# A change to a kernel

A Trainium2 kernel in Tile. Each change is traced through the code before it is run; then its result is given, and at the end why.

## The inputs

From the reference program:

~~~python
D_MODEL = 1024
BATCH = 1
SEQ = 512
DEPTH = 1
CTX_LEN = 256
GRID_W = 64
D_FF = 2816
N_MOD = 9
EPS = 1e-6
GDN_HEADS = D_MODEL // 128
GDN_HEAD_DIM = 128
GDN_WIDTH = GDN_HEADS * GDN_HEAD_DIM
CONV_K = 5
CHUNK = 64
POOL_WINDOWS = (2, 4, 8, 16)
POOL_GROUPS = len(POOL_WINDOWS)
POOL_WIDTH = D_MODEL // 2
POOL_GROUP_DIM = POOL_WIDTH // POOL_GROUPS
N_BRANCH = 2
QKV_END = 3 * GDN_WIDTH
AB_END = QKV_END + 4 * GDN_HEADS
GATE_END = AB_END + GDN_WIDTH
POOL_END = GATE_END + POOL_WIDTH
MIX_IN = POOL_END + N_BRANCH * D_MODEL
kernel_name = "hybrid_pool_gdn_macaron_dit"
_drawn_inputs = setup_inputs
def setup_inputs(seed: int = 0) -> dict:
    key = jax.random.key(seed)
    ks = jax.random.split(key, 24)
    f32 = jnp.float32
    def nrm(k, shape, fan_in):
        return jax.random.normal(k, shape, f32) * fan_in ** -0.5
    def gain(k, shape):
        return 1.0 + 0.02 * jax.random.normal(k, shape, f32)
    dt = jnp.exp(jax.random.uniform(ks[12], (DEPTH, 2, GDN_HEADS), f32, np.log(1e-3), np.log(1e-1)))
    return {
        "x": jax.random.normal(ks[0], (BATCH, SEQ, D_MODEL), f32),
        "c": jax.random.normal(ks[1], (BATCH, D_MODEL), f32),
        "ctx": jax.random.normal(ks[2], (BATCH, CTX_LEN, D_MODEL), f32),
        "c_ctx": jax.random.normal(ks[3], (D_MODEL,), f32),
        "w_ada": nrm(ks[4], (DEPTH, D_MODEL, N_MOD * D_MODEL), D_MODEL),
        "b_ada": 0.02 * jax.random.normal(ks[5], (DEPTH, N_MOD * D_MODEL), f32),
        "norm1_w": gain(ks[6], (DEPTH, D_MODEL)),
        "ffn1_w_in": nrm(ks[7], (DEPTH, D_MODEL, 2 * D_FF), D_MODEL),
        "ffn1_w_out": nrm(ks[8], (DEPTH, D_FF, D_MODEL), D_FF),
        "norm2_w": gain(ks[9], (DEPTH, D_MODEL)),
        "w_mix_in": nrm(ks[10], (DEPTH, D_MODEL, MIX_IN), D_MODEL),
        "conv_w": nrm(ks[11], (DEPTH, CONV_K, QKV_END), CONV_K),
        "a_log": jnp.log(jax.random.uniform(ks[13], (DEPTH, 2, GDN_HEADS), f32, 1.0, 16.0)),
        "dt_bias": dt + jnp.log(-jnp.expm1(-dt)),
        "gdn_norm_w": gain(ks[14], (DEPTH, GDN_HEAD_DIM)),
        "w_gdn_proj": nrm(ks[15], (DEPTH, GDN_WIDTH, D_MODEL), GDN_WIDTH),
        "pool_w": nrm(ks[16], (DEPTH, POOL_GROUPS, POOL_GROUP_DIM, POOL_GROUP_DIM), POOL_GROUP_DIM),
        "pool_scale": gain(ks[17], (DEPTH, POOL_WIDTH)),
        "w_pool_proj": nrm(ks[18], (DEPTH, POOL_WIDTH, D_MODEL), POOL_WIDTH),
        "w_mix_out": nrm(ks[19], (DEPTH, D_MODEL, D_MODEL), D_MODEL),
        "norm3_w": gain(ks[20], (DEPTH, D_MODEL)),
        "ffn2_w_in": nrm(ks[21], (DEPTH, D_MODEL, 2 * D_FF), D_MODEL),
        "ffn2_w_out": nrm(ks[22], (DEPTH, D_FF, D_MODEL), D_FF),
        "final_norm_w": gain(ks[23], (D_MODEL,)),
    }
def setup_inputs(seed=0):
    import zlib
    import numpy as np
    out = dict(_drawn_inputs(seed))
    spreads = {}
    factors = {'ctx': 4.516,
     'c_ctx': 4.424,
     'norm1_w': 6.365,
     'norm2_w': 5.582,
     'gdn_norm_w': 36.563,
     'pool_scale': 28.397,
     'norm3_w': 30.754,
     'final_norm_w': 8.107}
    for name, (base, spread) in spreads.items():
        noise = np.random.default_rng([zlib.crc32(name.encode()), seed]).standard_normal(out[name].shape)
        drawn = base * np.exp(spread * noise) if base else spread * noise
        out[name] = __import__('jax').numpy.asarray(drawn.astype(out[name].dtype))
    for name, factor in factors.items():
        out[name] = (out[name] * factor).astype(out[name].dtype)
    return out
~~~

## The kernel

This version passes the check below. Parts that the changes do not touch are left out, as marked.

~~~python
from contextlib import ExitStack
import numpy as np
import concourse.bass as bass
import concourse.tile as tile
from concourse import mybir
from concourse._compat import with_exitstack
F32 = mybir.dt.float32
F32R = mybir.dt.float32r
AF = mybir.ActivationFunctionType
ALU = mybir.AluOpType
AX = mybir.AxisListType
PSUM = bass.MemoryType.PSUM
DRAM = bass.MemoryType.DRAM
D = 1024
KT = 8
LAT = 512
CTX = 256
T = LAT + CTX
FF = 2816
NF = FF // 128
NP = NF // 2
EPS = 1e-6
QB = 8
AHEAD = 2
PAIRED = (0, 4, 1, 5, 2, 6, 3, 7)
G2 = ((0, 3), (3, 7), (7, 11))
WB = 4
H = 8
PARTS = {"lat": (0, LAT), "ctx": (LAT, CTX)}
BOTH = ("lat", "ctx")
ONLY = ("lat",)
R_BADA, R_N1, R_N2, R_N3, R_NF, R_PS, R_GN = 0, 72, 80, 88, 96, 104, 108
CHUNKS = ((4, 5, 0, 1, 2, 3), (5, 4, 3, 2, 1, 0))
C_TF, C_TB, C_SF, C_SB, C_CF, C_CB = range(6)
@with_exitstack
def layer_kernel(ctx, tc, a, out):
    nc = tc.nc
    act, dve, pool, pe, sp = nc.scalar, nc.vector, nc.gpsimd, nc.tensor, nc.sync
    base = ctx.enter_context(tc.tile_pool(name="base", bufs=1, reuse_waits="tile"))
    wp = ctx.enter_context(tc.tile_pool(name="wp", bufs=1, reuse_waits="tile"))
    ps = ctx.enter_context(tc.tile_pool(name="ps", bufs=8, space=PSUM))
    dr = ctx.enter_context(tc.tile_pool(name="dr", bufs=1, space=DRAM))
    def bank(tag="b"):
        return ps.tile([128, 512], F32, tag=tag, name=tag, bufs={"b": 4, "g": 2, "a": 2}[tag])
    turn = [0]
    def next_bank():
        turn[0] = (turn[0] + 1) % 4
        return bank("bgba"[turn[0]])
    xs_cm = tc.tile_pool(name="xs", bufs=1, reuse_waits="tile")
    xs = xs_cm.__enter__()
    hp_cm = tc.tile_pool(name="hp", bufs=1, side="right", reuse_waits="tile")
    hp = hp_cm.__enter__()
    hhi = hp.tile([128, KT, T], F32R, tag="hhi", name="hhi")
    hlo = hp.tile([128, KT, T], F32R, tag="hlo", name="hlo")
    bp_cm = tc.tile_pool(name="b12", bufs=1, side="right", reuse_waits="tile")
    bp = bp_cm.__enter__()
    cvec = bp.tile([16, 128], F32, name="cvec")
    sp.dma_start(out=cvec[0:8], in_=a["c"])
    sp.dma_start(out=cvec[8:16], in_=a["c_ctx"])
    ident = base.tile([128, 128], F32, name="ident")
    act.dma_start(out=ident, in_=a["consts"][0])
    xin_cm = tc.tile_pool(name="xin", bufs=1, reuse_waits="tile")
    xin = xin_cm.__enter__()
    tok = [xin.tile([128, D], F32, name=f"tok{i}") for i in range(6)]
    ssq = xs.tile([128, 6], F32, name="ssq")
    for i in range(6):
        src = a["x"][i * 128:(i + 1) * 128] if i < 4 else a["ctx"][(i - 4) * 128:(i - 3) * 128]
        sp.dma_start(out=tok[i], in_=src)
    ones = base.tile([128, 128], F32, name="ones")
    pool.memset(ones, 1.0)
    mhalf = base.tile([128, 32], F32, name="mhalf")
    pool.memset(mhalf, -0.5)
    sc = xs.tile([128, KT, 32], F32, name="sc")
    pool.memset(sc, 0.0)
    vb = bank("a")
    pe.transpose(vb[:, 0:16], cvec, ident[0:16, 0:16])
    for s in range(2):
        act.activation(out=sc[:, :, s], in_=vb[:, 8 * s:8 * s + 8], func=AF.Silu)
    rows = bp.tile([128, 2, 128], F32, name="rows")
    pool.memset(rows, 0.0)
    for r0, n, key in ((R_BADA, 72, "b_ada"), (R_N1, 8, "norm1_w"),
                       (R_N2, 8, "norm2_w"), (R_N3, 8, "norm3_w"), (R_NF, 8, "final_norm_w"),
                       (R_PS, 4, "pool_scale"), (R_GN, 1, "gdn_norm_w")):
        act.dma_start(out=rows[r0:r0 + n, 0, :], in_=a[key])
    act.dma_start(out=rows[0:120, 1, :], in_=a["conv_w"])
    vec = base.tile([128, 2, 128], F32, name="vec")
    vb = bank("a")
    pe.transpose(vb[:, 0:128], rows[:, 0, :], ident)
    pe.transpose(vb[:, 128:256], rows[:, 1, :], ident)
    dve.tensor_copy(out=vec.rearrange("p a b -> p (a b)"), in_=vb[:, 0:256])
    mods = base.tile([128, 72, 2], F32, name="mods")
    eff = base.tile([128, 4, KT, 2], F32, name="eff")
    def weights(src, k0, nk, c0, engs=(act, dve)):
        stg = wp.tile([128, KT, 128], F32, tag="stg", name="stg", bufs=2)
        sp.dma_start(out=stg[:, :nk], in_=src[k0 * 128:(k0 + nk) * 128, c0:c0 + 128].rearrange("(k p) m -> p k m", p=128))
        parts = [halves(stg[:, i:min(i + 4, nk)], *engs) for i in range(0, nk, 4)]
        return [(lambda k, e=e: parts[k // 4][e][:, k % 4]) for e in range(2)]
    def halves(w, first=act, second=dve):
        n = w.shape[1]
        hi = wp.tile([128, 4, 128], F32R, tag="whi", name="whi", bufs=WB)
        lo = wp.tile([128, 4, 128], F32R, tag="wlo", name="wlo", bufs=WB)
        (first.copy if first is act else first.tensor_copy)(out=hi[:, :n], in_=w)
        second.tensor_tensor(out=lo[:, :n], in0=w, in1=hi[:, :n], op=ALU.subtract)
        return hi[:, :n], lo[:, :n]
    def job(w, act_hi, act_lo, ks, parts, new=None):
        res = {p: (new or bank)() for p in parts}
        whi, wlo = w
        n = len(ks)
        for i, k in enumerate(ks):
            for j, (ww, hh) in enumerate(((whi, act_hi), (whi, act_lo), (wlo, act_hi))):
                for p in parts:
                    o, m = PARTS[p]
                    pe.matmul(res[p][:, :m], lhsT=ww(i), rhs=hh(k)[:, o:o + m],
                              start=(i == 0 and j == 0), stop=(i == n - 1 and j == 2))
        return res
    def ada(cts, tags="bb", room=None):
        for _ in ada_steps(cts, tags, room):
            pass
    def ada_steps(cts, tags="bb", room=None):
        b = bank(tags[0])
        for e, t in enumerate(cts):
            pl_, tag, bufs = room or (wp, "stg", 2)
            stg = pl_.tile([128, KT, 128], F32, tag=tag, name=tag, bufs=bufs)
            sp.dma_start(out=stg, in_=a["w_ada"][:, t * 128:(t + 1) * 128].rearrange("(k p) m -> p k m", p=128))
            for i in range(2):
                for j in range(4):
                    k = 2 * j + i
                    pe.matmul(b[32 * j:32 * j + 32, e * 128:(e + 1) * 128], lhsT=sc[:, k, :], rhs=stg[:, k, :],
                              start=(i == 0), stop=(i == 1))
        s = xs.tile([128, 256], F32, tag="ada", name="ada", bufs=1)
        dve.tensor_copy(out=s, in_=b[:, :256])
        yield
        b2 = bank(tags[1])
        for i in range(2):
            pe.transpose(b2[:, i * 128:(i + 1) * 128], s[:, i * 128:(i + 1) * 128], ident)
        r = xs.tile([128, 2, 2], F32, tag="adar", name="adar", bufs=2)
        dve.tensor_reduce(out=r, in_=b2[:, :256].rearrange("p (t j s) -> p t s j", t=2, j=4)[:, :, :2, :],
                          axis=AX.X, op=ALU.add)
        for i, t in enumerate(cts):
            dve.tensor_scalar(out=mods[:, t, :], in0=r[:, i, :], scalar1=vec[:, 0, R_BADA + t:R_BADA + t + 1],
                              scalar2=None, op0=ALU.add)
    def mod_scale(n, k, mod, rn):
        dve.tensor_scalar(out=eff[:, n, k, :], in0=mods[:, mod * 8 + k, :], scalar1=1.0,
                          scalar2=vec[:, 0, rn + k:rn + k + 1], op0=ALU.add, op1=ALU.mult)
    def mod_gate(n, mod, half):
        dve.tensor_scalar(out=eff[:, n], in0=mods[:, mod * 8:mod * 8 + 8, :], scalar1=0.5 if half else 1.0,
                          scalar2=None, op0=ALU.mult)
    def rstd_of(ssq, n, dim):
        v = wp.tile([128, 32], F32, tag="rs", name="rs", bufs=4)
        dve.tensor_scalar(out=v[:, :n], in0=ssq, scalar1=1.0 / dim, scalar2=EPS, op0=ALU.mult, op1=ALU.add)
        r = wp.tile([128, 32], F32, tag="rs", name="rs", bufs=4)
        pool.tensor_tensor(out=r[:, :n], in0=v[:, :n], in1=mhalf[:, :n], op=ALU.pow)
        return r
    def order(first, then):
        tc.add_manual_dep(then.ins, first.ins.name,
                          mybir.DependencyInfo(mybir.DependencyClass.NoSync, mybir.DependencyReason.DATA),
                          reason="the flags of the bank")
    def split_act(src, hi, lo):
        act.copy(out=hi, in_=src)
        dve.tensor_tensor(out=lo, in0=src, in1=hi, op=ALU.subtract)
    def norm_acc(tmp, acc, src, k, n, tag="sq", bufs=2):
        if k == 0:
            act.activation(out=acc[:, :n], in_=src, func=AF.Square)
        else:
            sq = tmp.tile([128, n], F32, tag=tag, name="sq", bufs=bufs)
            act.activation(out=sq, in_=src, func=AF.Square)
            dve.tensor_tensor(out=acc[:, :n], in0=acc[:, :n], in1=sq, op=ALU.add)
    def rstd_rows(tmp, acc, parts, ssq=None, tag="b", dtag=("diag", 1)):
        n = sum(PARTS[p][1] for p in parts)
        if ssq is None:
            ssq = bank(tag)
            for i in range(n // 128):
                pe.matmul(ssq[:, i:i + 1], lhsT=acc[:, i * 128:(i + 1) * 128], rhs=ones[:, 0:1])
        r = rstd_of(ssq[:, :n // 128], n // 128, D)
        diag = tmp.tile([128, n], F32, tag=dtag[0], name="diag", bufs=dtag[1])
        for i in range(n // 128):
            dve.tensor_scalar(out=diag[:, i * 128:(i + 1) * 128], in0=ident, scalar1=r[:, i:i + 1],
                              scalar2=None, op0=ALU.mult)
        bs, o = {}, 0
        for p in parts:
            m = PARTS[p][1]
            bs[p] = bank(tag)
            pe.matmul(bs[p][:, :m], lhsT=ones, rhs=diag[:, o:o + m])
            o += m
        return bs
    def modulated(tmp, rb, src, k, en, shift, parts, tag="nt", bufs=2, eng=dve):
        n = sum(PARTS[p][1] for p in parts)
        t = tmp.tile([128, n], F32, tag=tag, name="nt", bufs=bufs)
        for s, p in enumerate(parts):
            o, m = PARTS[p]
            eng.tensor_tensor(out=t[:, o:o + m], in0=src[:, o:o + m], in1=rb[p][:, :m], op=ALU.mult)
            act.activation(out=t[:, o:o + m], in_=t[:, o:o + m], func=AF.Identity, scale=eff[:, en, k, s:s + 1],
                           bias=mods[:, shift * 8 + k, s:s + 1])
        return t
    def products(n2, more):
        sz = 4 * n2
        per = KT * T // sz
        fh, fl = hhi.rearrange("p k t -> p (k t)"), hlo.rearrange("p k t -> p (k t)")
        res = []
        for j in range(8):
            src, i = ((fh, fl), j) if j < per else (more[:2], j - per) if j < 7 or len(more) == 2 else (more[2:], 0)
            res.append([t[:, i * sz:(i + 1) * sz].rearrange("p (k t) -> p k t", k=4) for t in src])
        return res
    def blocks_of(t, k, n2, dst):
        for j, x in zip((0, 7) if k < 4 else (1, 2), (t[:, :n2], t[:, n2:])):
            split_act(x, dst[j][0][:, k % 4], dst[j][1][:, k % 4])
    def blocks(dst):
        return lambda j, part, k: dst[(0, 7)[j] if k < 4 else (1, 2)[j]][part][:, k % 4]
    def combine(tmp, b11, b12, b21, b22, n2, put, bufs=1, eng=dve):
        def diff(x, y, name, t):
            if bufs:
                t = tmp.tile([128, n2], F32, tag=name, name=name, bufs=bufs)
            eng.tensor_tensor(out=t, in0=x, in1=y, op=ALU.subtract)
            return t
# ... lines 215 to 222 left out
    def combine_pair(tmp, t, kp, n2, dst, eng=dve):
        ta, tb = t[kp], t[kp + 4]
        combine(tmp, ta[:, :n2], ta[:, n2:], tb[:, :n2], tb[:, n2:], n2,
                lambda j, x: split_act(x, dst[j][0][:, kp], dst[j][1][:, kp]), 2, eng)
    def side_by_side(ws, outs, rhs, ks):
        for n, k in enumerate(ks):
            for w, o in zip(ws, outs):
                for e, (ww, part) in enumerate(((w[0], 0), (w[0], 1), (w[1], 0))):
                    for j, x in enumerate(o):
                        pe.matmul(x, lhsT=ww(k), rhs=rhs(j, part, k), start=n + e == 0, stop=n + e == len(ks) + 1)
            yield
    def plain(src, c0, rhs, n2, k0=0, nk=KT, tags=None):
        res = []
        for i in range(2):
            w = weights(src, k0, nk, c0 + 128 * i)
            res.append([(bank(tags[i]) if tags else next_bank())[:, :n2] for _ in range(2)])
            for _ in side_by_side([w], res[-1:], rhs, range(nk)):
                pass
        return res
    def quad_weights(tmp, deep, src, c0, rows=None):
        r0, nk = rows or (0, KT)
        nh = nk // 2
        h = []
        for i in range(2):
            stg = tmp.tile([128, 4, 256], F32, tag="qst", name="qst", bufs=2 + deep)
# ... lines 248 to 253 left out
        s1 = tmp.tile([128, 4, 128], F32, tag="qs1", name="qs1", bufs=1)[:, :nh]
        s2 = tmp.tile([128, 4, 128], F32, tag="qs2", name="qs2", bufs=deep)[:, :nh]
# ... lines 256 to 266 left out
    class Quads:
        def __init__(self, tmp, todo, deep):
            self.tmp, self.todo, self.ready, self.deep = tmp, list(todo), [], deep
        def begin(self):
            gen = quad_weights(self.tmp, self.deep, *self.todo.pop(0))
            self.ready = [gen, next(gen)]
        def __call__(self, rhs, n2):
            if not self.ready:
                self.begin()
            gen, w1 = self.ready
            self.ready = []
            return quad(self, gen, w1, next(gen), rhs, n2)
    def quad(quads, gen, w1, w6, rhs, n2):
        nh = w1[0].shape[1]
        A, B, C, E = (next_bank()[:, :n2] for _ in range(4))
        def prod(w, j, o, first):
            for k in range(nh):
                for i, (ww, part) in enumerate(((w[0], 0), (w[0], 1), (w[1], 0))):
                    pe.matmul(o, lhsT=ww[:, k], rhs=rhs(j, part, k), start=first and k + i == 0, stop=k + i == nh + 1,
                              skip_group_check=not first)
        def q(name="q"):
            return quads.tmp.tile([128, n2], F32, tag="q", name=name, bufs=QB)
# ... lines 289 to 299 left out
        w2, w3 = next(gen), next(gen)
        prod(w2, 1, A, False)
        prod(w3, 2, C, False)
        c12 = q()
        dve.tensor_tensor(out=c12, in0=u2, in1=C, op=ALU.add)
        w4 = next(gen)
        if quads.todo:
            quads.begin()
        prod(w4, 3, E, False)
        dve.tensor_tensor(out=u2, in0=u2, in1=E, op=ALU.add)
        return [[A, c12], [u2, c22]]
    xT = xs.tile([128, KT, T], F32, name="xT")
    ehi = xs.tile([128, 6 * T], F32R, tag="ehi", name="ehi")
    elo = xs.tile([128, 6 * T], F32R, name="elo")
    rhs1 = products(T // 2, (ehi, elo, bp.tile([128, 2 * T], F32R, name="bhi"), bp.tile([128, 2 * T], F32R, name="blo")))
    adx_cm = tc.tile_pool(name="adx", bufs=1, side="right", reuse_waits="tile")
    adx = adx_cm.__enter__()
    for i in range(6):
        sq = xin.tile([128, D], F32, tag="sq", name="sq", bufs=1)
# ... lines 319 to 327 left out
    with tc.tile_pool(name="pl", bufs=1, reuse_waits="tile") as pl:
        rb = rstd_rows(pl, None, BOTH, ssq, "g")
        rows_ = {}
        for p in BOTH:
            rows_[p] = pl.tile([128, PARTS[p][1]], F32, name="row" + p)
# ... lines 333 to 337 left out
        for n in range(KT + AHEAD):
            if n < KT:
                k = PAIRED[n]
                ada((k, 8 + k), "aa", (adx, "adx", 5))
                mod_scale(0, k, 1, R_N1)
            n -= AHEAD
# ... lines 344 to 354 left out
    def ffn(fp, w_in, w_out, rhs, parts, groups, res, gate, last_hook, trickle, first, deep, before_last=None, final=None):
# ... lines 356 to 359 left out
        def project_seq(g):
            return [] if g[1] - g[0] == 1 else [(w_out, 128 * m, (2 * g[0], 2 * (g[1] - g[0]))) for m in range(0, KT, 2)]
        def project7(fs, last):
            for m in range(0, KT, 2):
                c = quads(lambda j, part, k: (ahi, alo)[part][fs[2 * k]][:, j], n2)
                for i in range(2):
# ... lines 366 to 372 left out
                    if last:
                        last_hook(m + i)
                if not last:
                    trickle()
        def whole(j, part, k):
            return rhs[j][part][:, k]
        seq = []
        for g, (g0, g1) in enumerate(groups):
            for pr in range(max(g0, 1), g1):
                out = g and pr == g0
                seq += [(w_in, 256 * pr)] + out * project_seq(groups[g - 1]) + [(w_in, FF + 256 * pr)]
        quads = Quads(fp, seq + project_seq(groups[-1]), deep)
        quads.begin()
        for g0, g1 in groups:
            pairs = range(g0, g1)
            for pr in pairs:
                src = quads(whole, n2) if pr else first[0]
                g = [[fp.tile([128, n2], F32, tag="q", name="q", bufs=QB) if i + j == 0 or not pr else src[i][j]
                      for j in range(2)] for i in range(2)]
                for i, j in ((0, 0), (0, 1), (1, 1), (1, 0)):
                    act.activation(out=g[i][j], in_=src[i][j], func=AF.Silu)
                if pr == g0 and todo:
                    project7(todo, False)
                trickle()
                u = quads(whole, n2) if pr else first[1]
                hi = fp.tile([128, 7, n2], F32R, tag="ahi", name="ahi", bufs=most)
                lo = fp.tile([128, 7, n2], F32R, tag="alo", name="alo", bufs=most)
                ahi[2 * pr], alo[2 * pr] = hi, lo
                def put(j, x):
                    split_act(x, hi[:, j], lo[:, j])
                for i, j in ((0, 0), (0, 1), (1, 1), (1, 0)):
                    dve.tensor_tensor(out=g[i][j], in0=g[i][j], in1=u[i][j], op=ALU.mult)
                if final and pr == NP - 1:
                    for i in range(4):
                        put(i, g[i // 2][i % 2])
                else:
                    put(0, g[0][0])
                    put(2, g[1][1])
                    put(1, g[1][0])
                    combine(fp, g[0][0], g[0][1], g[1][0], g[1][1], n2, put, deep - 1)
                trickle()
            todo = [f for pr in pairs for f in (2 * pr, 2 * pr + 1)]
        if final:
            final(*([t[2 * NP - 2][:, 0:4].rearrange("p (f s) t -> p f (s t)", f=2) for t in (ahi, alo)]))
        else:
            before_last()
            project7(todo, True)
    fp_cm = tc.tile_pool(name="fp1", bufs=1, reuse_waits="tile")
    fp = fp_cm.__enter__()
    def last_pair(ahi, alo):
        acc = xs.tile([128, T], F32, tag="ehi", name="acc")
        wo = xs.tile([128, 2, 2, D], F32R, tag="elo", name="wo")
        for c in range(2):
            stg = wp.tile([128, KT, 128], F32, tag="stg", name="stg", bufs=2)
            w = stg.rearrange("p (k c) m -> p k (c m)", k=2)
            sp.dma_start(out=w, in_=a["ffn1_w_out"][FF - 256:FF, c * 512:(c + 1) * 512].rearrange("(k p) m -> p k m", p=128))
            split_act(w, wo[:, 0, :, c * 512:(c + 1) * 512], wo[:, 1, :, c * 512:(c + 1) * 512])
        w_first.extend(weights(a["w_mix_in"], 0, KT, c) for c in (3 * D, D))
        for k in range(KT):
            mod_scale(2, k, 4, R_N2)
        for s, p in enumerate(BOTH):
            o, n = PARTS[p]
            c = slice(o, o + n)
            for m in range(KT):
                x = xT[:, m, c]
                b = (bank("a") if s else next_bank())[:, :n]
                for _ in side_by_side([[lambda k, e=e: wo[:, e, k, 128 * m:128 * m + 128] for e in range(2)]], [[b]],
                                      lambda _, part, k: (ahi, alo)[part][:, k, c], range(2)):
                    pass
                dve.scalar_tensor_tensor(out=x, in0=b, scalar=eff[:, 1, m, s:s + 1], in1=x, op0=ALU.mult, op1=ALU.add)
                norm_acc(fp, acc[:, c], x, m, n, "qst", 3)
            if s == 0:
                sp.dma_start(out=x_dram, in_=xT[:, :, :LAT])
            rb = rstd_rows(fp, acc[:, c], (p,), tag="g", dtag=("qst", 3))[p][:, :n]
            for k in range(KT):
                t = fp.tile([128, n], F32, tag="qst", name="nt", bufs=3)
                shift = mods[:, 24 + k, s:s + 1]
                dve.scalar_tensor_tensor(out=t, in0=xT[:, k, c], scalar=eff[:, 2, k, s:s + 1], in1=rb, op0=ALU.mult, op1=ALU.mult)
                act.activation(out=hhi[:, k, c], in_=t, func=AF.Identity, bias=shift)
                dve.scalar_tensor_tensor(out=hlo[:, k, c], in0=t, scalar=shift, in1=hhi[:, k, c], op0=ALU.add, op1=ALU.subtract)
    w_first = []
    x_dram = dr.tile([128, KT, LAT], F32, name="x_dram")
    LATE = 2
    ada_left = [(t, t + 1) for t in range(16, 72, 2)]
    ada_open = []
    def trickle():
        for g in ada_open:
            next(g, None)
            if len(ada_left) == 24:
                mod_gate(1, 2, True)
        ada_open.clear()
        if len(ada_left) > LATE:
            ada_open.append(ada_steps(ada_left.pop(0)))
            next(ada_open[0])
    trickle()
    ffn(fp, a["ffn1_w_in"], a["ffn1_w_out"], rhs1, BOTH, [(i, min(i + 2, NP)) for i in range(0, NP, 2)], lambda m: xT[:, m, :],
        lambda m, s: eff[:, 1, m, s:s + 1], None, trickle, first, 1, final=last_pair)
    while ada_left:
        ada(ada_left.pop(0), "ag")
    mod_gate(3, 5, False)
    fp_cm.__exit__(None, None, None)
    xs_cm.__exit__(None, None, None)
    EH, EG = (act, pool), (act, dve)
    u_hi, u_lo = (lambda k: hhi[:, k]), (lambda k: hlo[:, k])
    w_mix = a["w_mix_in"]
    def bc(ap, shape):
        return ap.to_broadcast(shape)
    sm_cm = tc.tile_pool(name="sm", bufs=1, reuse_waits="tile")
    sm = sm_cm.__enter__()
    pj_cm = tc.tile_pool(name="pj", bufs=1, reuse_waits="tile")
    pj = pj_cm.__enter__()
    kf, qf, vf = {}, {}, {}
    def conv_silu(w, tl, parts, dst, r=None):
        r = r or job(w, u_hi, u_lo, range(KT), parts)
        raw = pj.tile([128, 776], F32, tag="raw", name="raw", bufs=1)
        cv = pj.tile([128, 772], F32, tag="cv", name="cv", bufs=1)
        n = 772 if len(parts) == 2 else 512
        tap = [vec[:, 1, 24 * t + tl:24 * t + tl + 1] for t in range(5)]
        pool.memset(raw[:, 0:2], 0.0)
        pool.memset(raw[:, 514:518], 0.0)
        act.copy(out=raw[:, 2:514], in_=r["lat"][:, :512])
        act.activation(out=cv[:, 0:512], in_=r["lat"][:, :512], func=AF.Copy, scale=tap[2])
        if len(parts) == 2:
            pool.memset(raw[:, 774:776], 0.0)
            pool.memset(cv[:, 512:516], 0.0)
            act.copy(out=raw[:, 518:774], in_=r["ctx"][:, :256])
            act.activation(out=cv[:, 516:772], in_=r["ctx"][:, :256], func=AF.Copy, scale=tap[2])
        for t in (0, 1, 3, 4):
            dve.scalar_tensor_tensor(out=cv[:, :n], in0=raw[:, t:t + n], scalar=tap[t], in1=cv[:, :n],
                                     op0=ALU.mult, op1=ALU.add)
        act.activation(out=dst[:, 0:512], in_=cv[:, 0:512], func=AF.Silu)
        if len(parts) == 2:
            act.activation(out=dst[:, 512:768], in_=cv[:, 516:772], func=AF.Silu)
    def head(h):
        for c0, tl, parts, store, tag, bufs in ((D, 8, BOTH, kf, "kf", 4), (0, 0, ONLY, qf, "qf", 4), (2 * D, 16, BOTH, vf, "vf", 2)):
            store[h] = pj.tile([128, T if len(parts) == 2 else LAT], F32, tag=tag, name=tag, bufs=bufs)
            if h == 0 and c0 == D:
                conv_silu(None, tl, parts, store[h], res_k)
            else:
                conv_silu(weights(w_mix, 0, KT, c0 + 128 * h, EH), tl + h, parts, store[h])
    def col(d, c, h):
        return d * 48 + c * 8 + h
    dtb = sm.tile([128, 2, 1, 8], F32, name="dtb")
    nega = sm.tile([128, 2, 1, 8], F32, name="nega")
    sp.dma_start(out=dtb.rearrange("p a b c -> p (a b c)"),
                        in_=a["dt_bias"].rearrange("a b -> (a b)").partition_broadcast(128))
    sp.dma_start(out=nega.rearrange("p a b c -> p (a b c)"),
                        in_=a["a_log"].rearrange("a b -> (a b)").partition_broadcast(128))
    act.activation(out=nega, in_=nega, func=AF.Exp)
    dve.tensor_scalar(out=nega, in0=nega, scalar1=-1.0, scalar2=None, op0=ALU.mult)
    res, res_k = ({p: bank() for p in BOTH} for _ in range(2))
    for p in BOTH:
        c = slice(PARTS[p][0], sum(PARTS[p]))
        for _ in side_by_side(w_first, [[r[p][:, :PARTS[p][1]]] for r in (res, res_k)],
                              lambda _, part, k: (hhi, hlo)[part][:, k, c], range(KT)):
            pass
    cumd = dr.tile([96, 128], F32, name="cumd")
    beta = sm.tile([128, 96], F32, name="beta")
    ecum = sm.tile([128, 96], F32, name="ecum")
    necum = sm.tile([128, 96], F32, name="necum")
    bwst = sm.tile([128, 6, 8, 2], F32, name="bwst")
    ncumc = sm.tile([128, 96], F32, name="ncumc")
    etot = sm.tile([128, 96], F32, name="etot")
    with tc.tile_pool(name="gp", bufs=1, reuse_waits="tile") as gp:
        cumc = gp.tile([128, 96], F32, name="cumc")
        wst = gp.tile([128, 96], F32, name="wst")
        tri = gp.tile([128, 6, 128], F32, name="tri")
        sp.dma_start(out=tri, in_=a["consts"][1:7].rearrange("i p f -> p i f"))
        abT = gp.tile([32, T], F32, name="abT")
# ... lines 542 to 547 left out
        ab = gp.tile([128, 4, 6, 8], F32, name="ab")
        dve.tensor_copy(out=ab, in_=b[:, 0:192].rearrange("p (c g h) -> p g c h", c=6, g=4))
        act.activation(out=beta, in_=ab[:, 0:2].rearrange("p g c h -> p (g c h)"), func=AF.Sigmoid)
        z = gp.tile([128, 2, 6, 8], F32, name="z")
# ... lines 552 to 554 left out
        sp_ = gp.tile([128, 96], F32, name="sp_")
        s1 = gp.tile([128, 96], F32, name="s1")
        s2 = gp.tile([128, 96], F32, name="s2")
        s3 = gp.tile([128, 96], F32, name="s3")
# ... lines 559 to 568 left out
        g = gp.tile([128, 2, 6, 8], F32, name="g")
# ... lines 570 to 593 left out
        rt = gp.tile([96, 128], F32, name="rt")
        dve.tensor_copy(out=rt, in_=b[0:96, 0:128])
        sp.dma_start(out=cumd, in_=rt)
    y_dram = dr.tile([4, 128, LAT], F32, name="y_dram")
    head(0)
    with tc.tile_pool(name="pb", bufs=1, reuse_waits="tile") as pb:
        phi = pb.tile([128, 4, 512], F32R, name="phi")
        plo = pb.tile([128, 4, 512], F32R, name="plo")
        pw = pb.tile([128, 4, 128], F32, name="pw")
        sp.dma_start(out=pw, in_=a["pool_w"].rearrange("(g p) m -> p g m", p=128))
        pwh = pb.tile([128, 4, 128], F32R, name="pwh")
        pwl = pb.tile([128, 4, 128], F32R, name="pwl")
        split_act(pw, pwh, pwl)
        for g2 in range(2):
            wh = pb.tile([128, KT, 256], F32R, tag="wh", name="wh", bufs=1)
            ws = pb.tile([128, KT, 256], F32, tag="ws", name="ws", bufs=2)
            sp.dma_start(out=ws, in_=w_mix[:, 4128 + 256 * g2:4384 + 256 * g2].rearrange("(k p) m -> p k m", p=128))
            wl = pb.tile([128, KT, 256], F32R, tag="wl", name="wl", bufs=1)
# ... lines 612 to 621 left out
        for g in range(4):
            iv = pb.tile([128, LAT], F32, tag="iv", name="iv", bufs=2)
            sp.dma_start(out=iv, in_=a["inv_area"][g].partition_broadcast(128))
            wst_ = pb.tile([128, 4, LAT], F32, tag="wst", name="wst", bufs=2)
            sp.dma_start(out=wst_, in_=a["window"][g].rearrange("(t p) m -> p t m", p=128))
            win = pb.tile([128, 4, LAT], F32R, tag="win", name="win", bufs=1)
# ... lines 628 to 632 left out
            df = pb.tile([128, LAT], F32, tag="df", name="df", bufs=2)
            dve.tensor_tensor(out=df, in0=r, in1=iv, op=ALU.mult)
            dh = pb.tile([128, LAT], F32R, tag="dh", name="dh")
            dl = pb.tile([128, LAT], F32R, tag="dl", name="dl")
            split_act(df, dh, dl)
            pr = job((lambda i: pwh[:, g], lambda i: pwl[:, g]), lambda k: dh, lambda k: dl, range(1), ONLY, lambda: bank("g"))
            y = pb.tile([128, LAT], F32, tag="df", name="df", bufs=2)
# ... lines 640 to 642 left out
    mp_cm = tc.tile_pool(name="mp", bufs=1, reuse_waits="tile")
    mp = mp_cm.__enter__()
    cum_rows = cumd.rearrange("(d c h) t -> d h c t", d=2, c=6)
    bg_dram = dr.tile([2 * KT, 128, LAT], F32, name="bg_dram")
    yg_dram = dr.tile([H, 128, LAT], F32, name="yg_dram")
    eye32 = mp.tile([128, 32], F32, name="eye32")
    sp.dma_start(out=eye32, in_=a["consts"][7, :, 0:32])
    first16 = mp.tile([128, 1], F32, name="first16")
    sp.dma_start(out=first16, in_=a["consts"][7, :, 32:33])
    powers = mp.tile([128, 10], F32, name="powers")
# ... lines 653 to 655 left out
    def g4(shape, name):
        return mp.tile(shape, F32, tag="g4", name=name, bufs=3)
    def s1(shape, name):
        return mp.tile(shape, F32, tag="s1", name=name, bufs=2)
    def units(t, n):
        return t.rearrange("p (u c) -> p u c", c=n)
    def front(h):
        kt = mp.tile([128, 6, 128], F32, tag="kt", name="kt", bufs=3)
        ss = mp.tile([128, 10], F32, tag="ss", name="ss", bufs=2)
        for c0, n in ((0, 4), (4, 2)):
# ... lines 666 to 669 left out
            for c in range(c0, c0 + n):
                sq = mp.tile([128, 128], F32, tag="sq", name="sq", bufs=2)
# ... lines 672 to 675 left out
        for c in range(4):
            sq = mp.tile([128, 128], F32, tag="sq", name="sq", bufs=2)
            act.activation(out=sq, in_=b[:, c * 128:(c + 1) * 128], func=AF.Square, accum_out=ss[:, 6 + c:7 + c])
        nv = mp.tile([128, 10], F32, tag="nv", name="nv", bufs=2)
        dve.tensor_scalar(out=nv[:, 0:6], in0=ss[:, 0:6], scalar1=EPS, scalar2=None, op0=ALU.add)
        dve.tensor_scalar(out=nv[:, 6:10], in0=ss[:, 6:10], scalar1=EPS, scalar2=128.0, op0=ALU.add, op1=ALU.mult)
        rr = mp.tile([128, 10], F32, tag="rr", name="rr", bufs=3)
        pool.tensor_tensor(out=rr, in0=nv, in1=powers, op=ALU.pow)
        r2 = mp.tile([128, 6], F32, tag="r2", name="r2", bufs=2)
        dve.reciprocal(out=r2, in_=nv[:, 0:6])
        bs = mp.tile([128, 2, 6], F32, tag="bs", name="bs", bufs=3)
        pool.tensor_tensor(out=bs, in0=beta.rearrange("p (d c h) -> p h d c", d=2, c=6)[:, h],
                           in1=bc(r2.unsqueeze(1), [128, 2, 6]), op=ALU.mult)
        nbs = mp.tile([128, 2, 6], F32, tag="nbs", name="nbs", bufs=2)
        pool.tensor_scalar(out=nbs, in0=bs, scalar1=-1.0, scalar2=None, op0=ALU.mult)
        w2 = mp.tile([128, 6, 2], F32, tag="w2", name="w2", bufs=3)
# ... lines 692 to 695 left out
        vt = mp.tile([128, 6, 128], F32, tag="vt", name="vt", bufs=3)
# ... lines 697 to 703 left out
    def invert(h):
        bs, nbs = st[h][3:5]
        crow = []
        for d in range(2):
            t = mp.tile([128, 6, 128], F32, tag="row", name="crow", bufs=3)
            sp.dma_start(out=t, in_=cum_rows[d, h].partition_broadcast(128))
            crow.append(t)
        L = mp.tile([128, 12, 128], F32, tag="L", name="L", bufs=2)
        aqk = mp.tile([128, 8, 128], F32, tag="aqk", name="aqk", bufs=2)
        arg = mp.tile([128, 2, 6, 128], F32, tag="arg", name="arg", bufs=1)
# ... lines 714 to 733 left out
        for d in range(2):
            aq = aqk[:, d * 4:d * 4 + 4]
            dve.tensor_tensor(out=aq, in0=b.rearrange("p (c x) -> p c x", c=4), in1=arg[:, d, 0:4], op=ALU.mult)
            pool.affine_select(out=aq, in_=aq, pattern=[[0, 4], [1 - 2 * d, 128]], compare_op=ALU.is_ge, fill=0.0,
                               base=0, channel_multiplier=2 * d - 1)
        pool.memset(L[64:128, 0:6, 0:64], 0.0)
        st[h] += [L, aqk]
# ... lines 741 to 754 left out
        def blocks(t):
            return t.rearrange("p (s x) -> p s x", s=2)[:, :, 0:512].rearrange("p s (r c) -> p s r c", c=32)[:, :, 0:16, 0:16]
        av, tv = blocks(au), blocks(ti)
        yield
        for j in range(15):
            r, n = 15 - j, j + 1
            tm = mp.tile([128, 128], F32, tag="tm", name="tm", bufs=1)
# ... lines 762 to 765 left out
        U_ = g4([128, 32, 32], "tr1")
        dve.transpose(out=U_.rearrange("p a b -> p (a b)"), in_=ti[:, 0:1024])
        T_ = g4([128, 32, 32], "tr2")
        dve.transpose(out=T_, in_=ti[:, 0:1024].rearrange("p (x y) -> p y x", y=32))
        yield
        TN = mp.tile([128, 12, 64], F32, tag="TN", name="TN", bufs=1)
        U = mp.tile([128, 12, 64], F32, tag="U", name="U", bufs=1)
# ... lines 773 to 830 left out
    def scan(h):
        kt, vt, rr, bs, _, w2, L, aqk = st[h]
        S = None
        ot = mp.tile([128, 4, 128], F32, tag="ot", name="ot", bufs=1)
        for s in range(6):
            chunk = (CHUNKS[0][s], CHUNKS[1][s])
            lat = s >= 2
            def two(b, d):
                return b[:, d * 128:(d + 1) * 128]
            if s > 0:
# ... lines 841 to 843 left out
                R = mp.tile([128, 2, 128], F32, tag="rv", name="R", bufs=3)
# ... lines 845 to 863 left out
            if s < 5:
                vw = mp.tile([128, 2, 128], F32, tag="rv", name="vw", bufs=3)
                dve.tensor_tensor(out=vw, in0=b[:, :256].rearrange("p (i x) -> p i x", i=2),
                                  in1=bc(w2[:, s].unsqueeze(2), [128, 2, 128]), op=ALU.mult)
            if lat:
                vn = mp.tile([128, 2, 128], F32, tag="rv", name="vn", bufs=3)
                act.activation(out=vn[:, 0], in_=two(b, 0), func=AF.Copy, scale=bs[:, 0, chunk[0]:chunk[0] + 1])
                act.copy(out=vn[:, 1], in_=two(b, 1))
            if s < 5:
                b = bank("g")
                for d, c in enumerate(chunk):
                    pe.matmul(two(b, d), lhsT=kt[:, c], rhs=vw[:, d])
                Sn = mp.tile([128, 2, 128], F32, tag="S", name="S", bufs=2)
                sf = Sn.rearrange("p i x -> p (i x)")
                if s == 0:
                    act.copy(out=sf, in_=b[:, :256])
                else:
                    for d, c in enumerate(chunk):
                        q = col(d, c, h)
                        act.activation(out=Sn[:, d], in_=S[:, d], func=AF.Copy, scale=etot[:, q:q + 1])
                    dve.tensor_tensor(out=sf, in0=sf, in1=b[:, :256], op=ALU.add)
            if lat:
                for d, c in enumerate(chunk):
                    pe.matmul(two(ob, 2 + int(c != lo)), lhsT=aqk[:, d * 4 + c], rhs=vn[:, d])
                dst = ot[:, 0:4:3] if lo == 0 else ot[:, 1:3]
                dve.tensor_tensor(out=dst, in0=dst, in1=ob[:, 256:512].rearrange("p (k x) -> p k x", k=2), op=ALU.add)
            if s < 5:
                S = Sn
            yield
        so = mp.tile([128, 4], F32, tag="so", name="so", bufs=1)
        sq = mp.tile([128, 4, 128], F32, tag="yo", name="sqo", bufs=1)
        for c in range(4):
            act.activation(out=sq[:, c], in_=ot[:, c], func=AF.Square, scale=rr[:, 6 + c:7 + c], accum_out=so[:, c:c + 1])
        r = rstd_of(so, 4, 128)
        pool.tensor_tensor(out=r[:, 0:4], in0=r[:, 0:4], in1=rr[:, 6:10], op=ALU.mult)
        for c in range(4):
            act.activation(out=ot[:, c], in_=ot[:, c], func=AF.Copy, scale=r[:, c:c + 1])
        b = bank("g")
        for c in range(4):
            pe.transpose(b[:, c * 128:(c + 1) * 128], ot[:, c], ident)
        y = mp.tile([128, LAT], F32, tag="yo", name="y", bufs=1)
        dve.scalar_tensor_tensor(out=y, in0=b, scalar=vec[:, 0, R_GN:R_GN + 1], in1=sgate[h], op0=ALU.mult, op1=ALU.mult)
        sp.dma_start(out=yg_dram[h], in_=y)
    sgate = {}
    def gate(h):
        r = job(weights(w_mix, 0, KT, 3 * D + 32 + 128 * h, EG), u_hi, u_lo, range(KT), ONLY)
        sgate[h] = mp.tile([128, LAT], F32, tag="sgate", name="sgate", bufs=2)
        act.activation(out=sgate[h], in_=r["lat"], func=AF.Silu)
    def branch_gates():
        jobs = []
        for m in range(2 * KT):
            def one(m=m):
                r = job(weights(w_mix, 0, KT, 4640 + 128 * m, EG), u_hi, u_lo, range(KT), ONLY)
                t = mp.tile([128, LAT], F32, tag="bgate", name="bgate", bufs=1)
                act.copy(out=t, in_=r["lat"])
                sp.dma_start(out=bg_dram[m], in_=t)
            jobs.append(one)
        return jobs
    extra = branch_gates()
    ORDER = "sfifsisiissiis"
    SHARE = (3, 2, 0, 0, 0, 0, 0, 0, 6, 5)
    for k in range(-2, H):
        stages = {c: g(i) for c, g, i in (("s", scan, k), ("f", front, k + 2), ("i", invert, k + 1)) if 0 <= i < H}
        for c in ORDER:
            if c in stages:
                next(stages[c], None)
        for c in "sfi":
            for _ in stages.get(c, ()):
                pass
        if k >= -1 and k + 3 < H:
            head(k + 3)
        if 0 <= k + 1 < H:
            gate(k + 1)
        for f in extra[:SHARE[k + 2]]:
            f()
        extra = extra[SHARE[k + 2]:]
    assert not extra
    mp_cm.__exit__(None, None, None)
    pj_cm.__exit__(None, None, None)
    sm_cm.__exit__(None, None, None)
    xs2 = ctx.enter_context(tc.tile_pool(name="xs2", bufs=1, reuse_waits="tile"))
    xl = xs2.tile([128, KT, LAT], F32, name="xl")
    acc2 = xs2.tile([128, LAT], F32, name="acc2")
    mg_cm = tc.tile_pool(name="mg", bufs=1, reuse_waits="tile")
    mg = mg_cm.__enter__()
    def m2(name, bufs=2):
        return mg.tile([128, LAT], F32, tag=name, name=name, bufs=bufs)
    zhi, zlo = hhi[:, :, 0:LAT], hlo[:, :, 0:LAT]
    with tc.tile_pool(name="yp", bufs=1, reuse_waits="tile") as yp:
        yghi = yp.tile([128, KT, LAT], F32R, name="yghi")
        yglo = yp.tile([128, KT, LAT], F32R, name="yglo")
        yphi = yp.tile([128, 4, LAT], F32R, name="yphi")
        yplo = yp.tile([128, 4, LAT], F32R, name="yplo")
        pooled = yp.tile([128, KT, LAT], F32, name="pooled")
        for g in range(4):
            t = m2("yg", 2)
            sp.dma_start(out=t, in_=y_dram[g])
            split_act(t, yphi[:, g], yplo[:, g])
        for m in range(0, KT, 2):
            for e in range(2):
                gp_ = m2("gp")
                sp.dma_start(out=gp_, in_=bg_dram[m + e])
                act.activation(out=gp_, in_=gp_, func=AF.Sigmoid)
                y = job(weights(a["w_pool_proj"], 0, 4, 128 * (m + e)), lambda k: yphi[:, k], lambda k: yplo[:, k], range(4), ONLY)["lat"]
                dve.tensor_tensor(out=pooled[:, m + e], in0=gp_, in1=y, op=ALU.mult)
        for h in range(H):
            t = m2("yg", 2)
            sp.dma_start(out=t, in_=yg_dram[h])
            split_act(t, yghi[:, h], yglo[:, h])
        sp.dma_start(out=xl, in_=x_dram)
        for m in range(0, KT, 2):
            for e in range(2):
                gg_ = m2("gg")
                sp.dma_start(out=gg_, in_=bg_dram[KT + m + e])
                act.activation(out=gg_, in_=gg_, func=AF.Sigmoid)
                y = job(weights(a["w_gdn_proj"], 0, KT, 128 * (m + e)), lambda k: yghi[:, k], lambda k: yglo[:, k], range(KT), ONLY, next_bank)["lat"]
                dve.tensor_tensor(out=gg_, in0=gg_, in1=y, op=ALU.mult)
                yp_ = pooled[:, m + e]
                dve.tensor_tensor(out=yp_, in0=yp_, in1=gg_, op=ALU.add)
                split_act(yp_, zhi[:, m + e], zlo[:, m + e])
    mg_cm.__exit__(None, None, None)
    e2 = ctx.enter_context(tc.tile_pool(name="e2", bufs=1, reuse_waits="tile"))
    ehi = e2.tile([128, 4 * LAT], F32R, name="ehi2")
    elo = e2.tile([128, 4 * LAT], F32R, name="elo2")
    mn_cm = tc.tile_pool(name="mn", bufs=1, reuse_waits="tile")
    mn = mn_cm.__enter__()
    for m in range(0, KT, 2):
        for e in range(2):
            r = job(weights(a["w_mix_out"], 0, KT, 128 * (m + e)), lambda k: zhi[:, k], lambda k: zlo[:, k], range(KT), ONLY, next_bank)["lat"]
            dve.scalar_tensor_tensor(out=xl[:, m + e], in0=r, scalar=eff[:, 3, m + e, 0:1], in1=xl[:, m + e],
                                     op0=ALU.mult, op1=ALU.add)
            norm_acc(mn, acc2, xl[:, m + e], m + e, LAT)
    ws = [weights(a["ffn2_w_in"], 0, KT, c) for c in (0, 128)]
    for k in range(KT):
        mod_scale(2, k, 7, R_N3)
    mod_gate(1, 8, True)
    rb = rstd_rows(mn, acc2, ONLY)
    rhs2 = products(LAT // 2, (ehi, elo))
# ... lines 1002 to 1012 left out
    with tc.tile_pool(name="fp2", bufs=1, reuse_waits="tile") as fp:
        late = []
        def room():
            hp_cm.__exit__(None, None, None)
            p = ctx.enter_context(tc.tile_pool(name="op", bufs=1, side="right", reuse_waits="tile"))
            late.append(p)
            late.append(p.tile([128, 4, D], F32, name="ot"))
        def finish(m):
            p, ot = late
            norm_acc(p, acc2, xl[:, m], m, LAT)
            y = p.tile([128, LAT], F32, tag="xw", name="xw", bufs=2)
            act.activation(out=y, in_=xl[:, m], func=AF.Copy, scale=vec[:, 0, R_NF + m:R_NF + m + 1])
            b = bank()
            for c in range(4):
                pe.transpose(b[:, c * 128:(c + 1) * 128], y[:, c * 128:(c + 1) * 128], ident)
            act.copy(out=ot[:, :, m * 128:(m + 1) * 128], in_=b.rearrange("p (c x) -> p c x", c=4))
# ... lines 1029 to 1041 left out
def make_consts():
    i = np.arange(128)
    p, f = i[:, None], i[None, :]
    small = np.zeros((128, 128))
    small[:, 0:32] = p % 32 == f[:, 0:32]
    small[:, 32] = i % 32 < 16
    m = [p == f, p <= f, p >= f, p > f, p < f, (p <= f) * 1.0 - (p <= 63), (p >= f) * 1.0 - (p >= 64), small]
    return np.stack([np.asarray(t, np.float32) for t in m])
def make_window():
    t = np.arange(512)
    r, c = t // 64, t % 64
    out = []
    for w in (2, 4, 8, 16):
        def near(i, n):
            lo, hi = np.clip(i - w // 2, 0, n), np.clip(i + w // 2, 0, n)
            return (i[:, None] >= lo[None, :]) & (i[:, None] < hi[None, :])
        m = (near(r, 8) & near(c, 64)).astype(np.float32)
        out.append(m - np.diag(m.sum(0)))
    return np.stack(out).astype(np.float32)
def make_inv_area():
    r = np.arange(8)
    cidx = np.arange(64)
    rows = []
    for w in (2, 4, 8, 16):
        nr = np.clip(r + w // 2, 0, 8) - np.clip(r - w // 2, 0, 8)
        ncol = np.clip(cidx + w // 2, 0, 64) - np.clip(cidx - w // 2, 0, 64)
        rows.append((1.0 / (nr[:, None] * ncol[None, :])).reshape(-1))
    return np.stack(rows).astype(np.float32)
SHAPES = {
# ... lines 1071 to 1077 left out
def host_arrays(inputs):
    arrays = {k: np.ascontiguousarray(np.asarray(inputs[k])).reshape(s) for k, s in SHAPES.items()}
    arrays["consts"] = make_consts()
    arrays["inv_area"] = make_inv_area()
    arrays["window"] = make_window()
    return arrays
def kernel(**inputs):
    import concourse.bacc as bacc
    from concourse.bass_utils import run_bass_kernel_spmd
    arrays = host_arrays(inputs)
    nc = bacc.Bacc("TRN2", target_bir_lowering=False, num_devices=1)
    aps = {k: nc.dram_tensor(f"in_{k}_dram", v.shape, F32, kind="ExternalInput").ap() for k, v in arrays.items()}
    o = nc.dram_tensor("out_0_dram", (1, LAT, D), F32, kind="ExternalOutput").ap()
    with tile.TileContext(nc) as tc:
        layer_kernel(tc, aps, o)
    r = run_bass_kernel_spmd(nc, [{f"in_{k}_dram": v for k, v in arrays.items()}], core_ids=[0])
    return r.results[0]["out_0_dram"]
~~~

## The check

Each version is built for the chip and then run in the instruction-level simulator with its race detector on. The run must end, and the outputs must be finite and agree with the reference within bounds. A version can fail by a data race, a semaphore race, a deadlock, NaN or inf, wrong values, a read of memory that it has not written, or a refusal by the build. The simulator fills memory that was never written with NaN and refuses most reads of bytes that still belong to an earlier tile. Tile gives a tile its slot at its first write; tiles of one tag take their slots in the order in which the code first writes them, while other ready work may be reordered; a deadlock over slots is found when the kernel is built.

## Change 1, to the kernel above

~~~diff
--- before.py
+++ after.py
@@ -70,7 +70,7 @@
     pool.memset(ones, 1.0)
     mhalf = base.tile([128, 32], F32, name="mhalf")
     pool.memset(mhalf, -0.5)
-    sc = xs.tile([128, KT, 32], F32, name="sc")
+    sc = base.tile([128, KT, 32], F32, name="sc")
     pool.memset(sc, 0.0)
     vb = bank("a")
     pe.transpose(vb[:, 0:16], cvec, ident[0:16, 0:16])
@@ -127,13 +127,13 @@
                     k = 2 * j + i
                     pe.matmul(b[32 * j:32 * j + 32, e * 128:(e + 1) * 128], lhsT=sc[:, k, :], rhs=stg[:, k, :],
                               start=(i == 0), stop=(i == 1))
-        s = xs.tile([128, 256], F32, tag="ada", name="ada", bufs=1)
+        s = wp.tile([128, 256], F32, tag="ada", name="ada", bufs=1)
         dve.tensor_copy(out=s, in_=b[:, :256])
         yield
         b2 = bank(tags[1])
         for i in range(2):
             pe.transpose(b2[:, i * 128:(i + 1) * 128], s[:, i * 128:(i + 1) * 128], ident)
-        r = xs.tile([128, 2, 2], F32, tag="adar", name="adar", bufs=2)
+        r = wp.tile([128, 2, 2], F32, tag="adar", name="adar", bufs=2)
         dve.tensor_reduce(out=r, in_=b2[:, :256].rearrange("p (t j s) -> p t s j", t=2, j=4)[:, :, :2, :],
                           axis=AX.X, op=ALU.add)
         for i, t in enumerate(cts):
@@ -453,12 +453,13 @@
     w_first = []
     x_dram = dr.tile([128, KT, LAT], F32, name="x_dram")
     LATE = 2
-    ada_left = [(t, t + 1) for t in range(16, 72, 2)]
+    ada_left = [(t, t + 1) for t in range(16, 40, 2)]
+    ada_late = [(t, t + 1) for t in range(40, 72, 2)]
     ada_open = []
     def trickle():
         for g in ada_open:
             next(g, None)
-            if len(ada_left) == 24:
+            if len(ada_left) == len(range(24, 40, 2)):
                 mod_gate(1, 2, True)
         ada_open.clear()
         if len(ada_left) > LATE:
@@ -469,7 +470,6 @@
         lambda m, s: eff[:, 1, m, s:s + 1], None, trickle, first, 1, final=last_pair)
     while ada_left:
         ada(ada_left.pop(0), "ag")
-    mod_gate(3, 5, False)
     fp_cm.__exit__(None, None, None)
     xs_cm.__exit__(None, None, None)
     EH, EG = (act, pool), (act, dve)
@@ -922,6 +922,7 @@
     extra = branch_gates()
     ORDER = "sfifsisiissiis"
     SHARE = (3, 2, 0, 0, 0, 0, 0, 0, 6, 5)
+    ADA_SHARE = (0, 0, 2, 2, 3, 3, 3, 3, 0, 0)
     for k in range(-2, H):
         stages = {c: g(i) for c, g, i in (("s", scan, k), ("f", front, k + 2), ("i", invert, k + 1)) if 0 <= i < H}
         for c in ORDER:
@@ -936,8 +937,12 @@
             gate(k + 1)
         for f in extra[:SHARE[k + 2]]:
             f()
+        for cts in ada_late[:ADA_SHARE[k + 2]]:
+            ada(cts)
+        ada_late = ada_late[ADA_SHARE[k + 2]:]
         extra = extra[SHARE[k + 2]:]
-    assert not extra
+    assert not extra and not ada_late
+    mod_gate(3, 5, False)
     mp_cm.__exit__(None, None, None)
     pj_cm.__exit__(None, None, None)
     sm_cm.__exit__(None, None, None)
~~~

### Trace

1. The diff, hunk by hunk.
   - `sc` moves from pool `xs` to `base`: 8·32·4 = 1024 bytes per partition.
   - The `ada` and `adar` tiles move from `xs` to `wp`: 1024 bytes, plus two of 16 bytes, each padded by the allocator.
   - `ada_left` shrinks from t = 16..70 to t = 16..38, and a new list `ada_late` takes 40..70. The comparison in `trickle` changes from 24 to `len(range(24, 40, 2))`.
   - `mod_gate(3, 5, False)` leaves its place after the drain of `ada_left`.
   - `ADA_SHARE` is added.
   - The head loop now calls `ada(cts)` by share. The assertion covers `ada_late`, and `mod_gate(3, 5, False)` follows the loop. The calls touch tags `stg` and `b`, and columns 40..71 of `mods`.

2. Does `sc` outlive its old pool legitimately? The late calls read `lhsT=sc[:, k, :]` after `xs_cm.__exit__`, so pool `base`, which is entered on `ctx`, is open for them. Its writers, `pool.memset(sc, 0.0)` and the two Silu activations, come before every reader under the same name. The engines are unchanged: the matmul still reads SBUF and writes PSUM.

3. Are `s` and `r` sound in `wp`? `s` has one slot. The copy `dve.tensor_copy(out=s, ...)` of a new pair follows the two transposes of the pair before it, because `trickle` first runs `next(g, None)` on the open generator and only then opens another. Inside `ada` each generator is run to its end. The code therefore places the next first write of the slot after the last reads of the old tile. The tags `ada` and `adar` are used by no other printed `wp` tile. `r` has two slots and is consumed in the same resumption of the generator that writes it.

4. Space: while `xs` is open, the bytes only move from one pool to another. After `xs` closes there are about 2 KiB more than before. The sizes of the `mp` phase cannot be fully formed because front, invert and scan are partly left out, so nothing is concluded from a sum.

5. The list lengths. `range(16, 40, 2)` holds 12 pairs: (16,17), (18,19) and so on to (38,39). The constant `len(range(24, 40, 2))` is 8. After four pops the list has 8 entries. The fifth call of `trickle` finishes the fourth pair (22,23), sees 8 and calls `mod_gate(1, 2, True)`, which reads `mods` columns 16..23. All eight are written by then. The call then pops (24,25), so 8 is not seen again at a later check. The gate fires once and at the right point.

6. How far does `trickle` go? Its guard is `if len(ada_left) > LATE` with `LATE = 2`. Call 1 pops (16,17) and leaves 11. Call 5 pops (24,25) and leaves 7. Call 10 pops (34,35) and leaves 2. Call 11 finishes (34,35), and 2 > 2 is false, so nothing is opened. Every later call is idle. The printed lines of `ffn` call `trickle` twice per pair over 11 pairs, 22 times, so call 11 is reached within `ffn`. More calls cannot lower the list below 2. The pairs left over are (36,37) and (38,39).

7. Before the change the list ran to 70, so the two left over were (68,69) and (70,71). These belong to mod 8, which is first read by `mod_gate(1, 8, True)` much later. Now the leftovers belong to mod 4, columns 32..39. Who reads those, and when?

8. `last_pair` is passed as `final=last_pair`, and `ffn` ends with `if final:` and `final(...)`. It contains `for k in range(KT): mod_scale(2, k, 4, R_N2)`. `mod_scale` reads `mods[:, mod * 8 + k, :]`, which is column 32 for k = 0, column 35 for k = 3, column 36 for k = 4 and column 39 for k = 7. Columns 32..35 come from pairs (32,33) and (34,35), which `trickle` has completed.

9. Columns 36..39 are written only by `ada` for the pairs (36,37) and (38,39). The one remaining printed caller is `while ada_left: ada(ada_left.pop(0), "ag")`, which stands after the `ffn(...)` call returns. Could a printed line drain them sooner? `trickle` cannot, by its guard. `last_pair` itself contains no call of `ada`. The prologue loop runs `ada((k, 8 + k), ...)`, which covers columns 0..15 only, and `ada_late` starts at 40. The left out lines of `ffn` and `project7` are not guessed at.

10. Can scheduling rescue the read? Tile tracks the dependency in the order in which the code makes the accesses. A read traced before the write becomes a write-after-read edge, so the `tensor_scalar` of `mod_scale(2, 4, 4, R_N2)` is held before the write of column 36. `mods` is one tile of a `base` pool with a single slot, and no earlier writer of those four columns exists. The DVE instruction therefore reads never-written bytes on every schedule.

11. What would follow from the bytes if the read went through: `eff[:, 2, 4..7]` would get NaN from filled memory. It would then scale `t`, `hhi` and `hlo` for k = 4..7, and through those the mixer. The unwritten read comes first, and a NaN could only be its consequence. The shift `mods[:, 24 + k, ...]` reads 24..31, which are complete.

12. The rest, briefly. `ADA_SHARE` sums to 2+2+3+3+3+3 = 16, and `ada_late` has 16 pairs, so the assertion holds. `mod_gate(3, 5, False)` reads 40..47 after the loop and before `eff[:, 3, ...]` is used for `w_mix_out`. Mods 6, 7 and 8 (48..71) are read later still. The late `ada` takes tag `b` banks with the default `"bb"`, and each call consumes its banks before the next one.

13. Weighing: the moved buffers, the gate count and the late shares hold. The split of the list leaves the unchanged `LATE = 2` holding back the two pairs that `last_pair` needs. That fault is fixed by program order and does not depend on timing. The forecast is a read of never-written columns 36..39 of `mods` in `mod_scale(2, k, 4, R_N2)`. NaN in the output would be the later symptom if the check reports that instead.

Verdict before the run: it reads memory that it has not written, or goes out of bounds (chance of passing: 3 in 100).

### Result

The version read memory that it had not written, or went out of bounds.

~~~text
RuntimeError: Attempt to read data for sbuf tensor mods_123 (id: 22) accessed memory that's uninitialized
~~~

## Trying a fix

Steps 8 to 10 of the trace found this fault. The message names `mods_123`, the `mods` tile whose columns 36..39 `mod_scale(2, k, 4, R_N2)` reads inside `ffn`, while `LATE = 2` still holds back (36,37) and (38,39). A repair must let `trickle` finish both pairs before `last_pair`.

~~~diff
--- before.py
+++ after.py
@@ -453,5 +453,5 @@
     w_first = []
     x_dram = dr.tile([128, KT, LAT], F32, name="x_dram")
-    LATE = 2
+    LATE = 0
     ada_left = [(t, t + 1) for t in range(16, 40, 2)]
     ada_late = [(t, t + 1) for t in range(40, 72, 2)]
~~~

With `LATE = 0` the twelfth call of `trickle` opens (38,39) and the thirteenth finishes it. The first call and two per pair make 23, so all of `mods` 16..39 is written before `last_pair`. The gate still fires once, at length 8. No tile grows, and the failing version was already built, so space is a small risk. A value or race fault in the late `ada` calls could have been hidden, but the printed lines show none. Chance of passing: 93 in 100.

The patched version passed the check.

The run confirms that 36..39 of `mods` are written before `last_pair`, and it shows no second fault; the patched version was not run on a chip. The patch cures the fault. It gives up the hold-back that left two pairs for after `ffn`, and `while ada_left:` stays as an empty loop. The forecast's 23 calls leave out those that `project7` makes under `if not last:`, so 23 is a floor, which is enough. The forecast's "must" is too strict: `trickle` need not be what finishes the two pairs, since a drain of `ada_left` placed before the `mod_scale(2, k, 4, R_N2)` loop would also put the writes before the reads.

## Why change 1 failed

A value must be written at an earlier point of program order than its first read; the rule comes from the code and the message. Before the change the list ran to 70, so the guard held back (68,69) and (70,71), first read by `mod_gate(1, 8, True)` after the drain. A chip would be harmed too (not run): `eff[:, 2, 4..7]` would take whatever bytes lay there, and the later write does not recompute it.

The trace in hindsight. Step 9 decided it, with steps 6 and 8, which hold on the pairs left over and their first reader. Step 6 counts 22 calls in `ffn` and leaves out those of `project7`; more calls do not lower the list below `LATE`, so its conclusion stands. The result settles that the unwritten read is met before any NaN symptom, as step 11 ordered it. Step 9 set the left-out lines of `ffn` and `project7` aside, and the message agrees with it. The patched version keeps the `sc`, `ada` and `adar` moves and the late shares, so the space question that step 4 left open closes for the build.

To carry over. When a list of deferred work is shortened or split but a hold-back count such as `LATE` stays, recount which entries are now held back, and check that their first reader comes after the loop that drains them.
